# A change to a kernel

A Trainium2 kernel in raw Bass. Each change is traced through the code before it is run; then its result is given, and at the end why.

## The inputs

From the reference program:

~~~python
D_MODEL = 1024
BATCH = 1
SEQ = 256
DEPTH = 2
CHUNK = 64
EPS = 1e-6
PLE_DIM = 256
D_FF = 2816
FFN_RES = 0.5
N_EVEN = (DEPTH + 1) // 2
N_ODD = DEPTH // 2
GLA_HEADS = 4
GLA_V = D_MODEL // 2
GLA_DV = GLA_V // GLA_HEADS
GLA_QK = GLA_V // 2
GLA_DK = GLA_QK // GLA_HEADS
GLA_RANK = 16
GLA_GATE_TEMP = 16.0
LRU_WIDTH = D_MODEL // 2
LRU_BLOCKS = 8
LRU_BW = LRU_WIDTH // LRU_BLOCKS
CONV_W = 4
LRU_C = 8.0
MIX0_SPLITS = [int(c) for c in np.cumsum([GLA_QK, GLA_QK, GLA_V, GLA_V, GLA_RANK, LRU_WIDTH])]
MIX0_COLS = 2 * GLA_QK + 2 * GLA_V + GLA_RANK + 2 * LRU_WIDTH
MIX0_OUT = GLA_V + LRU_WIDTH
HG_DK = 128
HG_HEADS = D_MODEL // HG_DK
HG_DV = 128
HG_K = HG_HEADS * HG_DK
HG_V = HG_HEADS * HG_DV
MIX1_SPLITS = [HG_K, 2 * HG_K, 2 * HG_K + HG_V]
MIX1_COLS = 2 * HG_K + 2 * HG_V
GRID_W = 64
CTX_LEN = 256
ATTN_BLOCK = 128
ROPE_BASE = 10000.0
RMS_EPS = 1e-6
DIFF_HEADS = 4
DIFF_HEAD_DIM = 64
NA_HEADS = 8
NA_HEAD_DIM = 64
NA_WIN_ROWS_MAX = 8
NA_WIN_COLS = 16
def setup_inputs(seed=0):
    out = dict(first_inputs(seed))
    for name, value in second_inputs(seed + 1).items():
        if name != "x":
            out[name + "_2"] = value
    return out
def setup_inputs(seed=0):
    import zlib
    import numpy as np
    out = dict(_drawn_inputs(seed))
    spreads = {}
    factors = {'ple_norm': 4.208,
     'gla_gate_bias': 3.068,
     'gla_head_norm': 2.676,
     'lru_conv_b': 2.947,
     'lru_ba': 8.0,
     'lru_bx': 8.0,
     'hgrn_lb_logits': 8.0,
     'ada_b_2': 3.906,
     'norm_mix_2': 6.853,
     'norm_ffn_2': 5.949,
     'final_norm_2': 2.709,
     'diff_lambda_2': 4.459,
     'diff_subln_2': 8.0,
     'na_rpb_2': 8.0,
     'mla_q_norm_2': 8.0,
     'mla_kv_norm_2': 8.0}
    for name, (base, spread) in spreads.items():
        noise = np.random.default_rng([zlib.crc32(name.encode()), seed]).standard_normal(out[name].shape)
        drawn = base * np.exp(spread * noise) if base else spread * noise
        out[name] = jnp.asarray(drawn.astype(out[name].dtype))
    for name, factor in factors.items():
        out[name] = (out[name] * factor).astype(out[name].dtype)
    return out
~~~

## The kernel

This version passes the check below. Parts that the changes do not touch are left out, as marked.

~~~python
from contextlib import ExitStack
import numpy as np
import concourse.bass as bass
from concourse import mybir
F32 = mybir.dt.float32
U32 = mybir.dt.uint32
ALU = mybir.AluOpType
ACT = mybir.ActivationFunctionType
AX_X = mybir.AxisListType.X
P = 128
D = 1024
KT = D // P
S = 256
# ... lines 14 to 23 left out
RING = 12
SLOT = 2048
# ... lines 26 to 128 left out
def two_blocks(nc, T, out):
    with ExitStack() as ctx:
# ... lines 131 to 137 left out
        AR = sb("AR", [P, 19328])
        SX = sb("SX", [P, SLOT])
# ... lines 140 to 163 left out
        w_in = [sem(f"w_in{i}") for i in range(RING)]
# ... lines 165 to 176 left out
        def sig(name):
            if name not in named:
                named[name] = sem(name)
            return named[name]
# ... lines 181 to 218 left out
        TA, TB = SX[:, :], area(14336, SLOT)
# ... lines 220 to 230 left out
        loaded = {}
        def quarter(f, g, n):
            s, _ = loaded[f, "up", g][n]
            return ring[:, s, 0:4 * PAIRS[g // 2][1]]
        def down_half(f, j, n):
            s, _ = loaded[f, "down", j][n]
# ... lines 237 to 408 left out
        def _(pe):
# ... lines 410 to 437 left out
            def chunk(*dims):
                s, n = loads.next()
                pe.wait_ge(w_in[s], 16 * n + 16)
# ... lines 441 to 496 left out
            parts = [0]
            def modulation(a, b, count=1):
                n = max(g for g in PART_GROUPS if g <= parts[0])
                if parts[0] == 0:
                    pe.wait_ge(sig("sc_ready"), 1)
                if parts[0] == n:
# ... lines 503 to 505 left out
                for m in range(parts[0], parts[0] + count):
# ... lines 507 to 516 left out
                parts[0] += count
# ... lines 518 to 524 left out
            def feed_forward(f):
# ... lines 526 to 529 left out
                def arrive(part):
                    s, n = part
                    pe.wait_ge(w_in[s], n)
                def up(name, b, g, left, right, start):
# ... lines 534 to 544 left out
                def p1(g):
                    loaded[f, "up", g] = [(s, 16 * n + 16) for s, n in (loads.next() for _ in range(4))]
                    arrive(loaded[f, "up", g][0])
                    up("xa", X[g % 2], g, tokens_of(0, 0), quarter(f, g, 0), True)
                def p2(g):
                    arrive(loaded[f, "up", g][1])
                    pe.wait_ge(h_ready, first + 8)
                    up("y", Y[g % 2], g, tokens_of(0, 1), quarter(f, g, 1), True)
                def p6(g):
                    pe.wait_ge(sig("sums"), 28 * f + 2)
                    pe.wait_ge(sig("t2"), 12 * f + g + 1)
                    up("xb", X[g % 2], g, sums_of(1), TB, False)
                def p7(g):
                    pe.wait_ge(sig("sums"), 28 * f + 3)
                    pe.wait_ge(sig("t3"), 12 * f + g + 1)
                    up("z7", Z[g % 2], g, sums_of(2), quarter(f, g, 2), True)
                def p5(g):
                    pe.wait_ge(sig("t1"), 12 * f + g + 1)
                    up("xc", X[g % 2], g, sums_of(0), TA, False)
                def p3(g):
                    arrive(loaded[f, "up", g][3])
                    pe.wait_ge(sig("sums"), 28 * f + 4)
                    up("xd", X[g % 2], g, sums_of(3), quarter(f, g, 3), False)
                def p4(g):
                    pe.wait_ge(sig("t4"), 12 * f + g + 1)
                    up("z4", Z[g % 2], g, tokens_of(1, 1), quarter(f, g, 1), False)
                    held.extend(s for s, _ in loaded[f, "up", g])
# ... lines 572 to 631 left out
                def down(n, js):
# ... lines 633 to 635 left out
                    for j in js:
                        if n == 1:
                            loaded[f, "down", j] = [(s, 16 * c + 16) for s, c in (loads.next() for _ in range(2))]
                        lo, hi = loaded[f, "down", j]
# ... lines 640 to 643 left out
                        if n in (3, 5, 6, 7):
                            pe.wait_ge(sig("sums"), 28 * f + 4 * j + 4 + {5: 1, 6: 2, 7: 3, 3: 4}[n])
                        if n in (4, 5, 6, 7):
                            pe.wait_ge(sig({5: "t1", 6: "t2", 7: "t3", 4: "t4"}[n]), 12 * f + j + 7)
                        count = 1 if j == 5 else 2
                        a, h = down_half(f, j, 0), down_half(f, j, 1)
                        for k in range(count):
# ... lines 651 to 655 left out
                            if right is None:
                                right = (TA if n == 5 else TB)[:, D * (j % 2) + 512 * k:D * (j % 2) + 512 * (k + 1)]
# ... lines 658 to 664 left out
                        if n == 4 and j < 4:
                            held.extend(s for s, _ in loaded[f, "down", j])
# ... lines 667 to 695 left out
                for j in (4, 5):
                    held.extend(s for s, _ in loaded[f, "down", j])
# ... lines 698 to 870 left out
            def block2_pe():
# ... lines 872 to 1297 left out
                def moe(l):
# ... lines 1299 to 1380 left out
                    def up(pre, i, n=None):
# ... lines 1382 to 1415 left out
                    up(f"m{l}.p.", None)
# ... lines 1417 to 1421 left out
                    def one_round(pre, i, n):
# ... lines 1423 to 1434 left out
                        up(pre, i, n)
# ... lines 1436 to 1452 left out
                    emptied(pe, f"m{l}.t1", rounds - 1)
# ... lines 1454 to 1489 left out
        def _(dve):
            steps = [0]
            def step(ins):
                steps[0] += 1
                ins.then_inc(dve_step, 1)
                dve.wait_ge(dve_step, steps[0])
            def tt(o, a, b, op):
                return dve.tensor_tensor(o, a, b, op)
            def ts(o, a, s1, op0, s2=None, op1=ALU.bypass):
                return dve.tensor_scalar(o, a, s1, s2, op0, op1) if s2 is not None else dve.tensor_scalar(o, a, s1, None, op0)
            def stt(o, a, s, b, op0, op1):
                return dve.scalar_tensor_tensor(out=o, in0=a, scalar=s, in1=b, op0=op0, op1=op1)
            def take(name, o, view=None):
                b = filled(dve, name)
                v = halves(b) if view is None else view(bank[b])
                dve.tensor_copy(o, v).then_inc(free[b], 1)
            parts = [0]
            def modulation():
                n = PART_GROUPS[parts[0]]
                parts[0] += 1
                if n == 0:
                    take("ada0b", APART[:, 2:4, :])
                    emptied(dve, "ada0a")
                    emptied(dve, "ada0b")
                    return
                for half in range(2):
                    b = filled(dve, f"ada{n}{'ab'[half]}")
                    o = APART[:, 2 * half:2 * half + 2, :]
                    tt(o, o, halves(b), ALU.add).then_inc(free[b], 1)
                emptied(dve, f"ada{n}b")
            def modulation_columns():
                b = filled(dve, "mods")
                tt(MODS.rearrange("p l (v f) s -> p (l v) f s", f=KT), bank[b][:, 0:192].rearrange("p (f n s) -> p n f s", n=12, s=2),
                   col[:, COL["ada_b_2"]:COL["ada_b_2"] + 96].rearrange("p (n f) -> p n f", f=KT).unsqueeze(3)
                   .to_broadcast([P, 12, KT, 2]), ALU.add).then_inc(free[b], 1)
            def rstd(name):
                dve.wait_ge(std_ready, NORM_NO[name] + 1)
            def norm(name, gains, g0):
                rstd(name)
                for k in range(KT):
                    stt(H[:, k, 0:S], XC[:, k, 0:S], column(gains, g0 + k), RSTD[:, 0:S],
                        ALU.mult, ALU.mult).then_inc(h_ready, 1)
            ROOTS = RSTD[:, 0:S].unsqueeze(1).to_broadcast([P, 2, S])
            def presum(name):
                squares, at, done = sq_ready, SQ_BEFORE.get(name), sig("sum_ready")
                if name in CTX_NORMS:
                    squares, at, done = sig("c_squares"), 4 * CTX_NORMS.index(name), sig("c_sum_ready")
                a, b = squared(name)
                dve.wait_ge(squares, at + 2)
                tt(a[:, 0:2, :], a[:, 0:2, :], a[:, 2:4, :], ALU.add)
                dve.wait_ge(squares, at + 4)
                step(tt(b[:, 0:2, :], b[:, 0:2, :], b[:, 2:4, :], ALU.add))
                tt(a[:, 0:2, :], a[:, 0:2, :], b[:, 0:2, :], ALU.add).then_inc(done, 1)
            def first_x(g):
                for t in range(2):
                    b = filled(dve, f"x{t}{g}")
                    dve.tensor_copy(XC[:, 4 * g:4 * g + 4, t * P:(t + 1) * P],
                                    halves(b, P)).then_inc(x_ready, 1)
            def scaled_pair(n, after, gains, g0):
                dve.wait_ge(x_ready, x_pair(after, n))
                for k in (2 * n, 2 * n + 1):
                    ts(H[:, k, 0:S], XC[:, k, 0:S], column(gains, g0 + k), ALU.mult).then_inc(h_ready, 1)
            def scaled_x(name, after, gains, g0):
                for n in range(4):
                    if n % 2 == 0 and after == "init":
                        first_x(n // 2)
                    scaled_pair(n, after, gains, g0)
            def mod_gains(gains, l, part):
                g = col[:, COL[gains] + 8 * l:COL[gains] + 8 * l + 8].unsqueeze(2).to_broadcast([P, 8, 2])
                emptied(dve, "mods")
                step(stt(CA, MODS[:, l, 8 * part + 8:8 * part + 16, :], 1.0, g, ALU.add, ALU.mult))
            def ctx_scaled(name, k0, k1):
                dve.wait_ge(sig("c_std"), CTX_NORMS.index(name) + 1)
                for k in range(k0, k1):
                    stt(H[:, k, S:2 * S], XC[:, k, S:2 * S], CA[:, k, 1:2], roots(name)[1],
                        ALU.mult, ALU.mult).then_inc(sig("c_scaled"), 1)
            def set_up():
                step(dve.memset(SC, 0.0))
                for n, name in enumerate(("c_2", "c_ctx_2")):
                    ins = dve.tensor_copy(SC[:, :, 30 + n], col[:, COL[name]:COL[name] + 8])
                ins.then_inc(sig("sc_raw"), 1)
            def inputs_per_layer():
                for l in range(2):
# ... lines 1573 to 1578 stand in the diff
                    scaled_x("ffn0", after, "ffn_norm", 0)
                if f == 3:
                    modulation_columns()
                base = 12 * f
                def arrive(part):
                    s, n = part
                    dve.wait_ge(w_in[s], n)
                def t1(g):
                    parts = loaded[f, "up", g]
                    arrive(parts[0])
                    arrive(parts[2])
                    if g:
                        filled(dve, f"{pre}xc{g - 1}")
                    n = 4 * PAIRS[g // 2][1]
                    tt(TA[:, 0:n], quarter(f, g, 2), quarter(f, g, 0), ALU.subtract).then_inc(sig("t1"), 1)
                def t3(g):
                    arrive(loaded[f, "up", g][3])
                    dve.wait_ge(sig("t1"), base + g + 1)
                    tt(quarter(f, g, 2), quarter(f, g, 3), quarter(f, g, 2), ALU.subtract).then_inc(sig("t3"), 1)
                def t2(g):
                    arrive(loaded[f, "up", g][3])
                    dve.wait_ge(sig("t1"), base + g + 1)
                    if g:
                        filled(dve, f"{pre}xb{g - 1}")
                    n = 4 * PAIRS[g // 2][1]
                    tt(TB[:, 0:n], quarter(f, g, 3), TA[:, 0:n], ALU.subtract).then_inc(sig("t2"), 1)
                def t4(g):
                    arrive(loaded[f, "up", g][1])
                    filled(dve, f"{pre}y{g}")
                    dve.wait_ge(sig("t2"), base + g + 1)
                    n = 4 * PAIRS[g // 2][1]
                    tt(quarter(f, g, 1), quarter(f, g, 1), TB[:, 0:n], ALU.subtract).then_inc(sig("t4"), 1)
                def add(name, part, copied, g):
                    n = PAIRS[g // 2][1]
                    emptied(dve, f"{pre}{copied}{g}")
                    b = filled(dve, f"{pre}{name}{g}")
                    tt(PART[:, part, 0:n], PART[:, part, 0:n], bank[b][:, 0:n], ALU.add).then_inc(free[b], 1)
                def hidden(q, g):
                    n, t = PAIRS[g // 2][1], int(q[0]) - 1
                    if q == "12":
                        emptied(dve, f"{pre}xd{g - 1}")
                        b = filled(dve, f"{pre}xd{g}")
                        stt(SG[:, 2, 0:n], bank[b][:, 0:n], RC[:, 0:1], SG[:, 2, 0:n], ALU.mult, ALU.mult).then_inc(free[b], 1)
                        return
                    name, part, at = {"11": ("y", 0, 1), "22": ("z7", 2, 2), "21": ("z4", 1, 3)}[q]
                    emptied(dve, f"{pre}{name}{g}")
                    dve.wait_ge(sig("silu"), 3 * (3 * f + g // 2) + at)
                    stt(SG[:, QUAD[q], 0:n], PART[:, part, 0:n], RC[:, t:t + 1], SG[:, QUAD[q], 0:n],
                        ALU.mult, ALU.mult).then_inc(sig("hid"), 1)
                first = [H[:, 4 * j:4 * j + 4, i * P:(i + 1) * P] for i in range(2) for j in range(2)]
                dve.wait_ge(h_ready, H_AT[f"ffn{f}"])
# ... lines 1630 to 1638 stand in the diff
                if f == 0:
                    set_up()
                def second(g):
                    add("z7", 2, "xc", g)
                    if g % 2:
                        hidden("22", g)
                def third(g):
                    add("z4", 1, "xb", g)
                    if g % 2:
                        hidden("21", g)
                for g in range(6):
                    if g:
                        t1(g)
                        second(g - 1)
                        t3(g)
                        t2(g)
                        if g % 2 == 0:
                            hidden("12", g - 1)
                    add("y", 0, "xa", g)
                    if g % 2:
                        if g == 1:
                            rstd(f"ffn{f}")
                        hidden("11", g)
                    t4(g)
                    if g:
                        third(g - 1)
                    if g == 0 and f == 0:
                        inputs_per_layer()
                    if g in (0, 1) and f == 3:
                        for k in range(2):
                            take(f"ctx{g}{k}", XC[:, 4 * k:4 * k + 4, S + g * P:S + (g + 1) * P], lambda b: b[:, :].rearrange(
                                "p (a b) -> p a b", b=P))
                def d1(j):
                    count = 1 if j == 5 else 2
                    for part in loaded[f, "down", j]:
                        arrive(part)
                    if j < 2:
                        filled(dve, f"{pre}xc5")
                    else:
                        dve.wait_ge(sig("down"), 9 * f + 2 * j - 2)
                    lo = down_half(f, j, 0)
                    o = TA[:, D * (j % 2):D * (j % 2) + 512 * count].rearrange("p (k n) -> p k n", n=512)
                    tt(o, lo[:, :, 1], lo[:, :, 0], ALU.subtract).then_inc(sig("t1"), 1)
                def d3(j):
                    lo, hi = down_half(f, j, 0), down_half(f, j, 1)
                    dve.wait_ge(sig("t1"), base + j + 7)
                    tt(lo[:, :, 1], hi[:, :, 1], lo[:, :, 1], ALU.subtract).then_inc(sig("t3"), 1)
                def d2(j):
                    count = 1 if j == 5 else 2
                    a, o = [t[:, D * (j % 2):D * (j % 2) + 512 * count].rearrange("p (k n) -> p k n", n=512) for t in (TA, TB)]
                    dve.wait_ge(sig("t1"), base + j + 7)
                    tt(o, down_half(f, j, 1)[:, :, 1], a, ALU.subtract).then_inc(sig("t2"), 1)
                def d4(j):
                    count = 1 if j == 5 else 2
                    if j == 5:
                        filled(dve, f"{pre}d2")
                    else:
                        dve.wait_ge(sig("down"), 9 * f + 2 * j + 1)
                    dve.wait_ge(sig("t2"), base + j + 7)
                    hi, o = down_half(f, j, 1), TB[:, D * (j % 2):D * (j % 2) + 512 * count].rearrange("p (k n) -> p k n", n=512)
                    tt(hi[:, :, 0], hi[:, :, 0], o, ALU.subtract).then_inc(sig("t4"), 1)
                def hidden_quarters(j):
                    count = 1 if j == 5 else 2
                    if j % 2 == 0:
                        for q in QUAD:
                            emptied(dve, f"{pre}t{q}{j + 1}")
                    a11, a22, a12, a21 = [HT[:, q, 2 * j * P:(2 * j + count) * P] for q in range(4)]
                    s1, s2, s4 = [hidden_sums(j)[:, n, 0:count * P] for n in range(3)]
                    made, done = sig("sums"), 28 * f + 4 * j + 4
                    tt(s1, a21, a22, ALU.add).then_inc(made, 1)
                    dve.wait_ge(made, done + 1)
                    tt(s2, s1, a11, ALU.subtract).then_inc(made, 1)
                    tt(a21, a11, a21, ALU.subtract).then_inc(made, 1)
                    dve.wait_ge(made, done + 2)
                    tt(s4, a12, s2, ALU.subtract).then_inc(made, 1)
                def decay_arguments(h):
                    if h == 0:
                        dve.wait_ge(sig("logit_ln"), 1)
                        step(min0_minus(LOGG, LOGG, DECAY2[0][:, 0, 0:8]))
                        dve.wait_ge(sig("dist_in"), 32)
# ... lines 1719 to 1758 left out
                u4 = TB[:, 0:512]
# ... lines 1760 to 1786 left out
                for_ple(2)
                for_ple(3)
            def min0_minus(o, z, ln):
                return stt(o, z, 0.0, ln, ALU.min, ALU.subtract)
            def add_output(name):
                for c in range(4):
                    b = filled(dve, f"{name}.out{c}")
                    xs = XC[:, 2 * c:2 * c + 2, 0:S]
                    tt(xs, halves(b), xs, ALU.add).then_inc(x_ready, 1)
                    for n in ((0,), (1,), (), (2, 3))[c]:
                        scaled_pair(n, name, "ffn_norm", 8 if name == "mix0" else 24)
            for n, (_, start, rows) in enumerate(VEC_GROUPS):
                take(f"vec{n}", col[:, start:start + rows], lambda b: b[:, 0:rows])
            emptied(dve, "vec2")
            def mixer0():
                norm("mix0", "mix_norm", 0)
                modulation()
                lam = col[:, COL["lru_lambda"]:COL["lru_lambda"] + 4]
                dve.wait_ge(sig("lam_ln"), 1)
                step(min0_minus(LC[:, 0:4], lam, LC[:, 8:12]))
                step(ts(LC[:, 0:4], LC[:, 0:4], 8.0, ALU.mult))
                ts(LC[:, 4:8], LC[:, 0:4], -1.0, ALU.mult).then_inc(sig("lam_ready"), 1)
                take("lr", LR[0:16, :], lambda b: b[0:16, 0:S])
                take("k0", K0)
                b = filled(dve, "gate")
                ts(Z0[:, 0, :], bank[b][:, 0:S], column("gla_gate_bias", 0), ALU.add)
                ts(Z0[:, 1, :], bank[b][:, S:], column("gla_gate_bias", 1), ALU.add).then_inc(free[b], 1)
                step(dve.memset(XR[:, :, 0:3], 0.0))
                take("xr0", XR[:, 0:2, 3:])
                take("xr1", XR[:, 2:4, 3:])
                dve.wait_ge(sig("gate_ln"), 1)
                step(min0_minus(Z0, Z0, L0))
                step(ts(Z0, Z0, 1.0 / 16.0, ALU.mult))
                for j in range(2):
                    step(dve.tensor_tensor_scan(CUM0[:, j, :], const("reset"), Z0[:, j, :], 0.0, ALU.mult, ALU.add))
                cum = flat(CUM0).rearrange("p (c t) -> p c t", t=CH)
                tt(flat(L0).rearrange("p (c t) -> p c t", t=CH), cum[:, :, CH - 1:CH].to_broadcast([P, 2 * NCH, CH]),
                   cum, ALU.subtract).then_inc(sig("decay"), 1)
                emptied(dve, "xr1")
                for tap in range(4):
                    for i in range(4):
                        w = column("lru_conv_w", 4 * tap + i)
                        if tap == 0:
                            ins = ts(XV[:, i, :], XR[:, i, 0:S], w, ALU.mult, column("lru_conv_b", i), ALU.add)
                        else:
                            ins = stt(XV[:, i, :], XR[:, i, tap:tap + S], w, XV[:, i, :], ALU.mult, ALU.add)
                        if i == 3 and tap < 3:
                            step(ins)
                ins.then_inc(sig("conv"), 1)
                dve.wait_ge(sig("decay_exp"), 1)
                tt(KD0, K0, L0, ALU.mult).then_inc(sig("kdec"), 1)
                take("kdT", KTOK0)
                for c in range(NCH):
                    b = filled(dve, f"kv0.{c}")
                    if c == 0:
                        ins = dve.tensor_copy(ST0[:, 0:2, :], bank[b][:, 0:S].rearrange("p (j n) -> p j n", j=2))
                    else:
                        for j in range(2):
                            ins = stt(ST0[:, 2 * c + j, :], ST0[:, 2 * c - 2 + j, :], TOT0[:, j * NCH + c:j * NCH + c + 1],
                                      bank[b][:, j * P:(j + 1) * P], ALU.mult, ALU.add)
                    ins.then_inc(free[b], 1)
                    emptied(dve, f"kv0.{c}")
                for par in range(2):
                    take(f"o0.{par}", O0.rearrange("p (j r) n -> p r j n", r=2)[:, par])
                dve.wait_ge(sig("lru_exp"), 1)
                step(tt(U0, AA, AA, ALU.mult))
                stt(flat(U0), flat(U0), 1.0, flat(TH), ALU.add, ALU.mult).then_inc(sig("lru_arg"), 1)
                step(tt(IX, IX, XV, ALU.mult))
                modulation()
                emptied(dve, "xg1")
                for n in range(2):
                    pair = slice(2 * n, 2 * n + 2)
                    dve.wait_ge(sig("ostd0"), n + 1)
                    step(tt(O0[:, pair, :], O0[:, pair, :], ORS0[:, pair, :], ALU.mult))
                    stt(H[:, pair, 0:S], O0[:, pair, :], column("gla_head_norm"), G0[:, pair, :],
                        ALU.mult, ALU.mult).then_inc(sig("y0_ready"), 1)
                dve.wait_ge(sig("lru_root"), 1)
                step(tt(U0, U0, IX, ALU.mult))
                for i in range(4):
                    ins = dve.tensor_tensor_scan(TH[:, i, :], AA[:, i, :], U0[:, i, :], 0.0, ALU.mult, ALU.add)
# ... lines 1867 to 1872 stand in the diff
                norm("mix1", "mix_norm", 8)
                modulation()
                l0, l1 = [col[:, COL["hgrn_lb_logits"] + 8 * n:COL["hgrn_lb_logits"] + 8 * n + 8] for n in range(2)]
                top, e0, e1, lb, om, ln_lb, ln_om, gap, _ = [LB[:, n, :] for n in range(9)]
                step(tt(top, l0, l1, ALU.max))
                tt(e0, l0, top, ALU.subtract)
                tt(e1, l1, top, ALU.subtract).then_inc(sig("lb_arg"), 1)
                dve.wait_ge(sig("lb_exp"), 1)
                step(tt(top, e0, e1, ALU.add))
                step(dve.reciprocal(top, top))
                step(tt(e0, e0, top, ALU.mult))
                step(tt(e1, e1, top, ALU.mult))
                step(tt(lb, e0, e1, ALU.add))
                step(tt(lb, lb, e0, ALU.subtract))
                ts(om, lb, -1.0, ALU.mult, 1.0, ALU.add).then_inc(sig("lb_ready"), 1)
                for c in range(4):
                    take(f"z1.{c}", Z1[:, 2 * c:2 * c + 2, :])
                dve.wait_ge(sig("ln1a"), 1)
                step(tt(gap, ln_om, ln_lb, ALU.subtract))
                min0_minus(flat(T1), flat(Z1), flat(T1)).then_inc(sig("ls1"), 1)
                dve.wait_ge(sig("ln1b"), 1)
                for k in range(KT):
                    ins = ts(T1[:, k, :], T1[:, k, :], ln_om[:, k:k + 1], ALU.add, ln_lb[:, k:k + 1], ALU.max)
                step(ins)
                step(tt(T1, T1, T2, ALU.add))
                for k in range(KT):
                    ins = dve.tensor_tensor_scan(T2[:, k, :], const("reset"), T1[:, k, :], 0.0, ALU.mult, ALU.add)
                step(ins)
                cum = flat(T2).rearrange("p (c t) -> p c t", t=CH)
                tt(flat(T1).rearrange("p (c t) -> p c t", t=CH), cum[:, :, CH - 1:CH].to_broadcast([P, KT * NCH, CH]),
                   cum, ALU.subtract).then_inc(sig("decay"), 1)
                dve.wait_ge(sig("decay_exp"), 2)
                step(tt(KK1, KK1, T1, ALU.mult))
                for k in range(KT):
                    ins = ts(T2[:, k, :], KK1[:, k, :], om[:, k:k + 1], ALU.mult)
                ins.then_inc(sig("kdec"), 1)
                for t in range(2):
                    for g in range(2):
                        take(f"kdT1.{t}{g}", KTOK1[:, t, g * 512:(g + 1) * 512], lambda b: b[:, :])
                for c in range(NCH):
                    for g in range(2):
                        b = filled(dve, f"kv1.{c}{g}")
                        if c == 0:
                            ins = dve.tensor_copy(ST1[:, 4 * g:4 * g + 4, :], halves(b, P))
                        else:
                            for j in range(4):
                                h = 4 * g + j
                                ins = stt(ST1[:, 8 * c + h, :], ST1[:, 8 * (c - 1) + h, :],
                                          TOT1[:, h * NCH + c:h * NCH + c + 1], bank[b][:, j * P:(j + 1) * P],
                                          ALU.mult, ALU.add)
                        ins.then_inc(free[b], 1)
                    for g in range(2):
                        emptied(dve, f"kv1.{c}{g}")
                for g in range(4):
                    take(f"o1.{g}", T1[:, 2 * g:2 * g + 2, :])
                emptied(dve, "g1.3")
                for n in range(4):
                    pair = slice(2 * n, 2 * n + 2)
                    dve.wait_ge(sig("ostd1"), n + 1)
                    step(tt(T1[:, pair, :], T1[:, pair, :], KK1[:, pair, :], ALU.mult))
# ... lines 1933 to 1938 stand in the diff
                if l == 0:
                    modulation()
                if l == 1:
                    presum("even_c")
                if l == 1:
                    mod_gains("norm_mix_2", 0, 0)
                rstd(f"ple{l}")
                for c in range(4):
                    b = filled(dve, f"pg{l}.{c}")
                    tt(GT[:, c, :].rearrange("p (a b) -> p a b", b=S), halves(b), ROOTS, ALU.mult).then_inc(free[b], 1)
                    if l == 1 and c == 1:
# ... lines 1950 to 1955 stand in the diff
                    step(tt(GT[:, c, :], GT[:, c, :], bank[b][:, :], ALU.mult))
                    xs = XC[:, 2 * c:2 * c + 2, 0:S]
                    tt(xs, GT[:, c, :].rearrange("p (a b) -> p a b", b=S), xs, ALU.add).then_inc(x_ready, 1)
                    if l == 0:
                        scaled_pair(c, "ple0", "ffn_norm", 16)
            def block2_dve():
                def x_scaled(name):
                    rstd(name)
                    for k in range(KT):
                        stt(H[:, k, 0:S], XC[:, k, 0:S], CA[:, k, 0:1], roots(name)[1],
                            ALU.mult, ALU.mult).then_inc(scaled, 1)
                def softmaxes(seq, scale, between=None):
                    units, s = UNITS[seq], STREAM[seq]
                    k0, k1 = key_range(seq)
                    n = k1 - k0
                    st = ST_O if seq == "mla" else ST_E
                    def stats(u):
                        o = 8 * (u % 4)
                        return st[:, o:o + 2], st[:, o + 2:o + 4], st[:, o + 4:o + 6]
                    def with_bias(u):
                        return seq == "x" and units[u][0] == "na"
                    def maxima(u):
                        _, h, qt = units[u]
                        neg, count = stats(u)[0], comps(seq, u)
                        if with_bias(u):
                            b = filled(dve, f"x.s{u}.0")
                            filled(dve, turned_before(seq, u))
                            dve.wait_ge(sig(f"nbt{h % 4}"), 64 * (h // 4 + 1))
                            pr = probs(seq, u)
                            stt(pr[:, 0:S], bank[b][:, 0:S], scale, bias_place(h)[:, qt, :], ALU.mult, ALU.add)
                            ts(pr[:, S:], bank[b][:, S:], scale, ALU.mult).then_inc(free[b], 1)
                            emptied(dve, f"x.s{u}.0")
                            ins = dve.tensor_reduce(neg[:, 0:1], pr, AX_X, ALU.max)
                        else:
                            for c in range(count):
                                b = filled(dve, f"{seq}.s{u}.{c}")
                                ins = dve.tensor_reduce(neg[:, c:c + 1], bank[b][:, 0:n], AX_X, ALU.max)
                        step(ins)
                        ts(neg[:, 0:count], neg[:, 0:count], -1.0 if with_bias(u) else -scale, ALU.mult).then_inc(mx_ready, 1)
                    def normalise(u):
                        _, sums, rec = stats(u)
                        count = comps(seq, u)
                        if with_bias(u):
                            dve.wait_ge(exp_done, u - NA_FIRST + 1)
                        else:
                            emptied(dve, f"{seq}.s{u}.{count - 1}")
                        step(dve.reciprocal(rec[:, 0:count], sums[:, 0:count]))
                        p0 = probs(seq, u)
                        if count == 2:
                            p1 = probs(seq, u, 1)
                            step(ts(rec[:, 1:2], rec[:, 1:2], LAM[:, 2:3], ALU.mult))
                            step(ts(p1, p1, rec[:, 1:2], ALU.mult))
                            stt(p0, p0, rec[:, 0:1], p1, ALU.mult, ALU.add).then_inc(a_ready, 1)
                        else:
                            ts(p0, p0, rec[:, 0:1], ALU.mult).then_inc(a_ready, 1)
                    def output(pair):
                        kind, h, _ = units[2 * pair]
                        if narrow(seq, pair) and pair % 2 == 0:
                            return
                        b = filled(dve, f"{seq}.o{pair}")
                        at = h if kind == "diff" else 4 + h // 2 if kind == "na" else h // 2
                        dve.tensor_copy(H[:, at, s * S:(s + 1) * S], bank[b][:, 0:S]).then_inc(free[b], 1)
                    for u in range(len(units) + 4):
                        if u < len(units):
                            maxima(u)
                        if 1 <= u <= len(units):
                            normalise(u - 1)
                        if u >= 4 and u % 2 == 0 and (u - 4) // 2 < len(units) // 2:
                            output((u - 4) // 2)
                        if between is not None:
                            between(u)
                def gated_output(name, part, streams):
                    for f in range(KT):
                        if streams == 2:
                            b = filled(dve, f"{name}.out{f // 2}.{f % 2}")
                        else:
                            b = filled(dve, f"{name}.out{f // 2}")
                        for s in range(streams):
                            src = bank[b][:, s * S:(s + 1) * S] if streams == 2 else bank[b][:, (f % 2) * S:(f % 2 + 1) * S]
                            xs = XC[:, f, s * S:(s + 1) * S]
# ... lines 2036 to 2088 left out
                def even():
# ... lines 2090 to 2104 left out
                    step(tt(LAM[:, 2:3], LAM[:, 1:2], LAM[:, 0:1], ALU.subtract))
# ... lines 2106 to 2184 left out
                def softmax_shift(l, s):
# ... lines 2186 to 2195 left out
                    tt(lg, lg, mx.unsqueeze(2).to_broadcast([P, 2, NE]), ALU.subtract).then_inc(sig("lg_ready"), 1)
# ... lines 2197 to 2240 left out
                def moe(l):
# ... lines 2242 to 2295 left out
                    def turned_hidden(pre, i):
                        b = filled(dve, f"{pre}t1", i)
# ... lines 2298 to 2396 left out
        def _(act):
# ... lines 2398 to 2640 left out
            def block2_act():
# ... lines 2642 to 2644 left out
                def softmaxes(seq, scale, between=None):
# ... lines 2646 to 2649 left out
                    def exps(u):
                        o = 8 * (u % 4)
                        neg, sums = st[:, o:o + 2], st[:, o + 2:o + 4]
# ... lines 2653 to 2656 left out
                        for c in range(count):
                            pr = probs(seq, u, c)
                            if seq == "x" and units[u][0] == "na":
                                f(pr, pr, ACT.Exp, bias=neg[:, c:c + 1], accum_out=sums[:, c:c + 1]).then_inc(exp_done, 1)
                                continue
                            b = tiles[f"{seq}.s{u}.{c}"][0]
                            f(pr, bank[b][:, 0:k1 - k0], ACT.Exp, bias=neg[:, c:c + 1], scale=scale,
                              accum_out=sums[:, c:c + 1]).then_inc(free[b], 1)
# ... lines 2665 to 2972 left out
        def _(sp):
            loads = Ring()
            def load(src, *dims):
# ... lines 2976 to 2979 left out
                sp.dma_start(v, src).then_inc(w_in[s], 16)
# ... lines 2981 to 2984 left out
            parts = [0]
            def modulation():
                n = parts[0]
                parts[0] += 1
# ... lines 2989 to 3013 left out
            def block2_sp():
                def router(l):
                    load(rows(T["moe_router_2"][l]), KT, NE)
                def moe(l):
# ... lines 3018 to 3036 left out
                    def parts():
# ... lines 3038 to 3044 left out
                    def first_passes():
                        uses = straight()
                        for n in ISSUED[l] + tuple(n for n in range(len(uses)) if n not in ISSUED[l]):
                            at, part = uses[n]
                            w, q, g = parts()[part]
# ... lines 3050 to 3053 left out
                    def one_pass(n):
                        for w, q, g in parts():
# ... lines 3056 to 3124 left out
    arrays.update(const=resident, late=late, hot=hot)
# ... lines 3126 to 3134 left out
~~~

## The check

Each version is built for the chip and then run in the instruction-level simulator with its race detector on. The run must end, and the outputs must be finite and agree with the reference within bounds. A version can fail by a data race, a semaphore race, a deadlock, NaN or inf, wrong values, a read of memory that it has not written, or a refusal by the build. The simulator fills memory that was never written with NaN and refuses most reads of bytes that still belong to an earlier tile.

## Change 1, to the kernel above

~~~diff
--- before.py
+++ after.py
@@ -1573,6 +1573,14 @@
                     b = filled(dve, f"p{l}")
                     dve.tensor_copy(PT(l).rearrange("p k (t n) -> p t k n", t=2),
                                     bank[b][:, :].rearrange("p (t k n) -> p t k n", t=2, k=2)).then_inc(free[b], 1)
+            def first_differences(f):
+                parts = loaded[f, "up", 0]
+                for s, n in parts:
+                    dve.wait_ge(w_in[s], n)
+                tt(TA, quarter(f, 0, 2), quarter(f, 0, 0), ALU.subtract).then_inc(sig("t1"), 1)
+                dve.wait_ge(sig("t1"), 12 * f + 1)
+                tt(TB, quarter(f, 0, 3), TA, ALU.subtract).then_inc(sig("t2"), 1)
+                tt(quarter(f, 0, 2), quarter(f, 0, 3), quarter(f, 0, 2), ALU.subtract).then_inc(sig("t3"), 1)
             def feed_forward(f, after):
                 pre = f"f{f}."
                 if f == 0:
@@ -1630,9 +1638,8 @@
                 tt(XS[:, 0], first[2], first[3], ALU.add).then_inc(sig("sums"), 1)
                 dve.wait_ge(sig("sums"), 28 * f + 1)
                 tt(XS[:, 1], XS[:, 0], first[0], ALU.subtract).then_inc(sig("sums"), 1)
-                t1(0)
-                t2(0)
-                t3(0)
+                if f == 0:
+                    first_differences(0)
                 tt(XS[:, 2], first[0], first[2], ALU.subtract).then_inc(sig("sums"), 1)
                 tt(XS[:, 3], first[1], XS[:, 1], ALU.subtract).then_inc(sig("sums"), 1)
                 presum(f"ffn{f}")
@@ -1867,6 +1874,7 @@
                 step(ins)
                 tt(H[:, 4:8, 0:S], TH, XG, ALU.mult).then_inc(sig("y0_ready"), 1)
                 modulation()
+                first_differences(1)
                 add_output("mix0")
             def mixer1():
                 dve.wait_ge(sig("dt_out"), 16)
@@ -1933,6 +1941,7 @@
                     stt(H[:, pair, 0:S], T1[:, pair, :], column("hgrn_head_norm"), G1[:, pair, :],
                         ALU.mult, ALU.mult).then_inc(sig("y1_ready"), 1)
                 modulation()
+                first_differences(3)
                 add_output("mix1")
             def ple(l, after):
                 presum(f"ple{l}")
@@ -1950,6 +1959,8 @@
                         take("shift", SHIFT.rearrange("p (j r) -> p r j", r=2),
                              lambda b: b[:, 0:KT].rearrange("p (r j) -> p r j", r=2))
                         ctx_scaled("even_c", 0, KT)
+                    if l == 0 and c == 2:
+                        first_differences(2)
                 for c in range(4):
                     dve.wait_ge(sig("ple_gate"), 4 * l + c + 1)
                     b = filled(dve, f"pp{l}.{c}")
~~~

### Trace

**Step 1. Hunks in order.**
- Hunk 1 adds `first_differences(f)`. It waits on `w_in[s]` for the four chunks of `loaded[f, "up", 0]`. It writes TA (SX), TB (AR columns 14336 to 16383) and quarter 2 in place, and increments `t1`, `t2` and `t3`. It waits on `t1` at 12f+1.
- Hunk 2, in `feed_forward`: `t1(0)`, `t2(0)`, `t3(0)` go. `first_differences(0)` stands there only for f == 0.
- Hunk 3: `first_differences(1)` goes at the end of mixer0, after `modulation()` and before `add_output("mix0")`.
- Hunk 4: `first_differences(3)` goes at the same place in mixer1.
- Hunk 5: `first_differences(2)` goes into `ple(0, ...)`, in the first loop at c == 2.

**Step 2. Names and shapes of hunk 1.** `loaded` is filled by `p1` while the PE function is traced. That function stands before the DVE function, and the old `t1(0)` read the same key. Keys carry f, so all four exist.

The shapes use full TA and TB, while the old lines used `TA[:, 0:n]` with n = 4·PAIRS[0][1]. D_FF is 2816, half of it is 1408 = 11·128 columns, and `count = 1 if j == 5 else 2` agrees with 11 tiles. The three pairs then come to 512, 512 and 384, so n = 2048 for g = 0, which equals SLOT. Shapes agree. All operands are F32 in SBUF, legal for the vector engine.

**Step 3. Order inside `first_differences`.** t1 writes TA from quarters 2 and 0. The wait on `t1` at 12f+1 comes next. Then t2 reads TA and t3 overwrites quarter 2, which t1 read. Both are covered by that wait. Counts: each f gives 6 increments in `up` and 6 in `down`, 12 in all. For f = 1 the first increment makes 13 = 12·1+1, for f = 3 it makes 37 = 12·3+1. The PE waits `12 * f + g + 1` with g = 0 match. Counts close.

**Step 4. Can the early call hang?** At hunk 3 the vector engine waits for FFN1's first four chunks before it drains `mix0.out0` to `mix0.out3`. Do those loads depend on that drain? `y0_ready` was incremented before, so the PE can run the output projection into four banks out of eight and release its ring slots. The out weights take 1024·1024 / (128·2048) = 4 slots, the FFN chunks 4 more, and the ring has 12. Nothing printed makes the loads wait on the drain. The order of the loads on SP and the release of `held` slots are left out, so this is not fully closed; no cycle appears in the printed lines.

For hunk 5, at c == 2 banks of `pg0.0` to `pg0.2` have been given back. Up to five tiles (`pg0.3`, `pp0.0` to `pp0.3`) may wait, fewer than eight banks. No cycle is seen there either.

**Step 5. TA and TB before their new writes.** Earlier readers of TA and TB are the PE's `down` products of the previous FFN. Their results are drained by the vector engine before the next mixer or `ple` starts. In mixer0 and mixer1 the mixers' own AR tensors have had their last read by the `y0_ready` or `y1_ready` instruction, and `modulation()` ends with `emptied(dve, ...)`, a wait on the vector engine's own later increment. That orders the mixer reads before the write. In `ple` the place of GT relative to TA and TB is in left-out lines, so nothing can be said of it.

**Step 6. The removed block of hunk 2 and the waits that go with it.** The old queue in `feed_forward`, after `XS[:, 0]`:
1. `dve.wait_ge(sig("sums"), 28 * f + 1)`
2. `tt(XS[:, 1], XS[:, 0], first[0], ALU.subtract)`, which raises `sums` to 28f+2
3. `t1(0)`, raising `t1` to 12f+1
4. `t2(0)` and `t3(0)`, each with `dve.wait_ge(sig("t1"), base + g + 1)`
5. `tt(XS[:, 2], first[0], first[2], ...)`
6. `tt(XS[:, 3], first[1], XS[:, 1], ALU.subtract)`

Item 6 reads `XS[:, 1]`, written by item 2. Is there a wait of its own on `sums` at 28f+2? None is printed. What ordered it was the wait on `t1` in item 4: t1 sits behind item 2 on the strict FIFO, so its completion implies that of item 2.

**Step 7. The same stretch after the change.** For f = 0, `first_differences(0)` stands between and contains `dve.wait_ge(sig("t1"), 1)`, so item 6 is still ordered.

For f = 1 the queue is: wait `sums` >= 29; write `XS[:, 1]` (`sums` to 30); write `XS[:, 2]`; then `XS[:, 3] = first[1] - XS[:, 1]`. No wait stands between the write of `XS[:, 1]` and its read. The next wait, in `presum`, comes after the read. The `t1` wait now lies in mixer0, long before `XS[:, 1]` is written, so it orders nothing here. The same holds for f = 2 and f = 3.

**Step 8. Does queue order suffice?** The Trainium skill's VectorE page says that the DRAIN between two vector instructions does not make a same-engine read-after-write safe, and that a semaphore is needed. It also says one intervening vector instruction removed the stale read in measurement; here `XS[:, 2]` intervenes. So the silicon might read right bytes, but that is a measured effect and not an ordering edge, and the check runs a race detector.

The kernel itself treats such pairs as needing a wait: `step(...)` waits after each producer, `hidden_quarters` waits for `done + 2` before `s4` reads `s2`, although the write of `a21` stands between. That is exactly this pattern, with the wait kept. The read of `XS[:, 1]` is therefore unordered.

**Step 9. Remaining neighbours.** `XS[:, 2]` reads only `first`, covered by the `h_ready` wait. The PE's `p6` waits `sums` at 28f+2, `p7` at 28f+3, `p3` at 28f+4; counts are unchanged. `t4(0)` still waits `t2` at base+1, already met. For g >= 1 the loop is unchanged.

**Step 10. Weighing.** The certain fault is the lost ordering between the write and the read of `XS[:, 1]` on the vector engine for f = 1, present on every schedule. Possible lesser dangers are GT's place against TA or TB and ring order, both in unseen lines. The forecast is that the race detector will report `XS[:, 1]` in the second feed-forward.

Verdict before the run: it fails with a data race (chance of passing: 10 in 100).

### Result

The version failed with a data race.

~~~text
RaceCondition: Single-core race (core 0)
READ(AR) without proper synchronization with prior op WRITE(AR) which is DVE instruction #225, but this READ is only synchronized with DVE instructions through #224.
Prior Instruction I-7687 : DVE TensorTensor wait:S[sums]>=29 out=[dt.float32@AR_set+6144:[[19328, 128], [1, 512]]] in=[dt.float32@AR_set+5632:[[19328, 128], [1, 512]], dt.float32@H_set:[[4096, 128], [512, 4], [1, 128]]] op=AluOpType.subtract  update:S[sums]++1
Current Instruction I-7689 : DVE TensorTensor out=[dt.float32@AR_set+7168:[[19328, 128], [1, 512]]] in=[dt.float32@H_set+2048:[[4096, 128], [512, 4], [1, 128]], dt.float32@AR_set+6144:[[19328, 128], [1, 512]]] op=AluOpType.subtract  update:S[sums]++1
~~~

## Trying a fix

Steps 6 and 7 found this fault: I-7687 writes `XS[:, 1]` at AR+6144 after `sums` >= 29, and I-7689 reads it with DVE ordered only through #224. A wait on `sums` at 28 * f + 2, placed just before the read, supplies the edge for every f.

~~~diff
--- before.py
+++ after.py
@@ -1642,4 +1642,5 @@
                     first_differences(0)
                 tt(XS[:, 2], first[0], first[2], ALU.subtract).then_inc(sig("sums"), 1)
+                dve.wait_ge(sig("sums"), 28 * f + 2)
                 tt(XS[:, 3], first[1], XS[:, 1], ALU.subtract).then_inc(sig("sums"), 1)
                 presum(f"ffn{f}")
~~~

At `28 * f + 2` the wait counts the increments of `XS[:, 0]` and `XS[:, 1]`. The increment of `XS[:, 2]` comes from a later instruction of the same in-order engine, and `XS[:, 1]` itself waited for 28f+1, so the count should imply the write. `hidden_quarters` uses the same pattern with `done + 2`. No count changes and no cycle can form. The remaining risk is a second fault behind the first: TA or TB against GT in `ple`, or the early calls against left-out lines. Chance of passing: 66 in 100.

The patched version passed the check.

The run confirms that the wait closes the reported race and that no second fault stood behind it in the simulator; the patched version was not run on a chip. It cures the fault: the read now waits for the write's own increment. All the early calls stay. The vector engine gives up only running `XS[:, 3]` unheld behind `XS[:, 2]`; at f = 0 the new wait is already met. No run tested a hunk alone.

## Why change 1 failed

The deciding rule is the one that the race report applies: a read of bytes that an earlier instruction of the same engine wrote needs a wait that reaches that instruction, or an explicit drain between the two, and queue order does not count. Before the change, the `t1` waits at `base + g + 1` in `t2(0)` and `t3(0)` came behind the write and covered it.

Harm on a chip is unclear, as step 8 says, because `XS[:, 2]` intervenes.

The trace in hindsight. Steps 6 to 8 decided it, and they hold. Step 5 lists too few earlier readers: the vector engine's own `d2` reads TA and its `d4` reads TB as well. `sums` takes 4 + 6·4 = 28 increments per f and `t1` takes 12, so the counts agree.

Steps 2, 4 and 5 rested partly on left-out lines: the value of `PAIRS`, the body of `emptied`, the load order on SP, and the place of GT. The patched version keeps all the early `first_differences` calls and passes, so the open doubts over GT against TA and TB, and over ring order, close for the simulator. For f = 2 and 3 the missing wait was the same, but the failing run stopped at f = 1 and did not show it.

To carry over. When instructions with their waits are moved out from between a producer and a consumer on the vector engine, list which earlier writes those waits covered. Check that a wait which reaches each such write, through its own increment or that of a later compute instruction of the same engine, or an explicit drain, still stands between the write and its reader, for every loop index including those outside a kept `if`.
